# A change to a kernel

A Trainium2 kernel in raw Bass. Each change is traced through the code before it is run; then its result is given, and at the end why.

## The inputs

From the reference program:

~~~python
D_MODEL = 1024
BATCH = 1
SEQ = 256
DEPTH = 2
GRID_W = 64
CTX_LEN = 256
ROPE_BASE = 10000.0
EPS = 1e-6
N_MOD = 6
N_EVEN = (DEPTH + 1) // 2
N_ODD = DEPTH // 2
ATTN_BLK = 128
CONV_W = 4
CONV_PAD = (2, 1)
MLA_HEADS = 8
MLA_NOPE = 64
MLA_ROPE = 32
MLA_QK = MLA_NOPE + MLA_ROPE
MLA_V = 64
MLA_Q_RANK = 384
MLA_KV_RANK = 256
LRU_WIDTH = 512
LRU_BLOCKS = 8
LRU_BLOCK_DIM = LRU_WIDTH // LRU_BLOCKS
LRU_C = 8.0
AB_IN = MLA_Q_RANK + MLA_KV_RANK + MLA_ROPE + 2 * LRU_WIDTH
AB_OUT = MLA_HEADS * MLA_V + LRU_WIDTH
SWA_HEADS = 8
SWA_KV_HEADS = 2
SWA_HD = 64
WINDOW = 128
SSD_HEADS = 8
SSD_HD = 64
SSD_INNER = SSD_HEADS * SSD_HD
SSD_STATE = 128
SSD_GROUPS = 2
SSD_CHUNK = 128
SSD_CONV_DIM = SSD_INNER + 2 * SSD_GROUPS * SSD_STATE
CD_IN = SWA_HEADS * SWA_HD + 2 * SWA_KV_HEADS * SWA_HD + SSD_INNER + SSD_CONV_DIM + 2 * SSD_HEADS
CD_OUT = SWA_HEADS * SWA_HD + SSD_INNER
N_EXPERTS = 32
N_GROUPS = 4
EXPERTS_PER_GROUP = N_EXPERTS // N_GROUPS
TOP_K = 2
~~~

The reference program's inputs, by name, type and shape:

~~~text
x: float32 [1, 256, 1024]
c: float32 [1, 1024]
ctx: float32 [1, 256, 1024]
c_ctx: float32 [1024]
ada_w: float32 [2, 1024, 6144]
ada_b: float32 [2, 6144]
norm1_g: float32 [2, 1024]
norm2_g: float32 [2, 1024]
ab_w_in: float32 [1, 1024, 1696]
ab_w_out: float32 [1, 1024, 1024]
mla_q_norm_g: float32 [1, 384]
mla_w_q_up: float32 [1, 384, 768]
mla_kv_norm_g: float32 [1, 256]
mla_w_kv_up: float32 [1, 256, 1024]
mla_q_head_g: float32 [1, 96]
mla_k_head_g: float32 [1, 96]
lru_conv_w: float32 [1, 4, 512]
lru_conv_b: float32 [1, 512]
lru_w_a: float32 [1, 2, 8, 64, 64]
lru_b_a: float32 [1, 2, 512]
lru_w_x: float32 [1, 2, 8, 64, 64]
lru_b_x: float32 [1, 2, 512]
lru_lambda: float32 [1, 2, 512]
cd_w_in: float32 [1, 1024, 2320]
cd_w_out: float32 [1, 1024, 1024]
swa_q_head_g: float32 [1, 64]
swa_k_head_g: float32 [1, 64]
swa_sink: float32 [1, 8]
ssd_conv_w: float32 [1, 4, 1024]
ssd_conv_b: float32 [1, 1024]
ssd_a_log: float32 [1, 2, 8]
ssd_dt_bias: float32 [1, 2, 8]
ssd_d: float32 [1, 2, 8]
ssd_norm_g: float32 [1, 512]
router_w: float32 [1024, 32]
router_b: float32 [32]
moe_w_gate: float32 [2, 32, 1024, 512]
moe_w_up: float32 [2, 32, 1024, 512]
moe_w_down: float32 [2, 32, 512, 1024]
~~~

## The kernel

This version passes the check below. Parts that the changes do not touch are left out, as marked.

~~~python
import numpy as np
from contextlib import ExitStack
import concourse.bass as bass
from concourse import mybir
F32 = mybir.dt.float32
I32 = mybir.dt.int32
U32 = mybir.dt.uint32
ALU = mybir.AluOpType
ACT = mybir.ActivationFunctionType
AX = mybir.AxisListType
P = 128
D = 1024
KC = D // P
SEQ = 256
NT = 4
LT = SEQ // P
T = NT * P
NMOD = 6
EPS = 1e-6
BANK = 512
QR, KVR, RP = 384, 256, 32
NH, NOPE, QK, VD = 8, 64, 96, 64
LRU = 512
TM = QR + KVR + RP
HD = 64
KVH = 2
ST = 128
NE, NG, EPG, TOPK, DE = 32, 4, 8, 2, 512
MB = 32
MAXB = [(n * TOPK) // MB + NE for n in (2 * SEQ, SEQ)]
# ... lines 31 to 35 left out
        self.engine, self.sem, self.n = engine, sem, 0
    def step(self, ins):
        self.n += 1
        ins.then_inc(self.sem, 1)
        self.engine.wait_ge(self.sem, self.n)
# ... lines 41 to 45 left out
def cut(region, offset, *dims):
    n = int(np.prod(dims))
    flat = region[:, offset:offset + n]
    if len(dims) == 1:
        return flat
    names = "abcd"[:len(dims)]
    spec = f"p ({' '.join(names)}) -> p {' '.join(names)}"
    return flat.rearrange(spec, **{k: v for k, v in zip(names[1:], dims[1:])})
class Core:
    def __init__(self, nc, ctx, ins, outs):
# ... lines 56 to 59 left out
        self.ring = [sb("ring0", 12288), sb("ring1", 12288)]
        self.x_flat = sb("x", NT * D)
        self.h_flat = sb("h", NT * D)
        self.ht_flat = sb("ht", NT * D)
        self.scr = sb("scratch", 15360)
        self.x = cut(self.x_flat, 0, NT, D)
        self.h = cut(self.h_flat, 0, NT, D)
        self.ht = cut(self.ht_flat, 0, KC, T)
        self.ident = sb("ident", P)
# ... lines 69 to 74 left out
        self.ps = [ctx.enter_context(nc.psum_tensor(f"bank{b}", [P, BANK], F32)) for b in range(8)]
        self.mod = nc.dram_tensor("mod", [2, 2 * NMOD * D], F32).ap()
        self.sorted_out = nc.dram_tensor("sorted_out", [(MAXB[0] + 1) * MB, D], F32).ap()
        self.act_chain = Chain(nc.scalar, self.sem("act_chain"))
        self.dve_chain = Chain(nc.vector, self.sem("dve_chain"))
        self.pool_chain = Chain(nc.gpsimd, self.sem("pool_chain"))
        self.stage_sems = []
    def sem(self, name):
        self.n_sem += 1
        handle = self.nc.alloc_semaphore(name=f"{name}_{self.n_sem}")
        self.stage_sems.append(handle)
        return handle
    def done_semaphores(self, keep):
        done = [x for x in self.stage_sems if x not in keep]
        self.stage_sems = list(keep)
        return done
    def bank(self, b, *dims):
        return cut(self.ps[b], 0, *dims)
class Modulation:
    CH = NMOD * D // BANK
    Q = P // 32
# ... lines 96 to 99 left out
        self.ring = [cut(r, at, KC, BANK) for r, at in ring]
        self.scales = [a for a, (_, ch) in enumerate(self.chunks) if ch // 2 % 3 == 1]
        self.bias = tables[:, 0:self.n * P]
# ... lines 103 to 110 left out
        step, v = self.c.dve_chain.step, self.c.nc.vector
# ... lines 112 to 116 left out
        layer, ch = self.chunks[a]
# ... lines 118 to 143 left out
        last = v.tensor_tensor(part, self.c.ps[bank][:, 0:P], part, ALU.add)
# ... lines 145 to 172 left out
    streams = [(c.ident[:], i["ident"]), (c.x[:, 0:LT, :], i["x"].rearrange("b (t p) d -> p (b t) d", p=P)),
               (c.x[:, LT:NT, :], i["ctx"].rearrange("b (t p) d -> p (b t) d", p=P))]
# ... lines 175 to 177 left out
    product, row_done, stored = c.sem("ada_product"), c.sem("ada_row_done"), c.sem("mod_stored")
    with nc.Block() as block:
        @block.sync
        def _(sp):
            sp.dma_start(cond[:, 0, :], i["c"].rearrange("b (p k) -> p (b k)", k=KC)).then_inc(cond_in, 16)
            sp.dma_start(cond[:, 1, :], i["c_ctx"].rearrange("(p k) -> p k", k=KC)).then_inc(cond_in, 16)
            for a in range(md.n):
                if a >= len(md.ring):
                    sp.wait_ge(product, a - len(md.ring) + 1)
                md.load_weights(sp, a, w_in[a])
            sp.wait_ge(row_done, md.n)
            md.store(sp, stored)
            sp.wait_ge(stored, 16 * md.Q * len(md.segments))
        @block.gpsimd
        def _(pool):
            md.preset_tables(preset)
        @block.scalar
        def _(act):
            act.wait_ge(cond_in, 32)
            nc.scalar.activation(md.silu[:, :, :], cond[:, :, :], ACT.Silu).then_inc(cond_ready, 1)
            act.wait_ge(preset, 2)
            md.load_tables(act, tables_in)
            for dst, src in vectors + streams:
                act.dma_start(dst, src).then_inc(loaded, 16)
            act.wait_ge(tables_in, 16 * md.n_loads)
            act.wait_ge(loaded, n_setup)
        @block.tensor
        def _(pe):
            pe.wait_ge(columns, 1)
            for a in range(md.n):
                pe.wait_ge(w_in[a], 16)
                md.product(a, a).then_inc(product, 1)
            pe.wait_ge(loaded, n_setup)
            nc.tensor.transpose(c.ps[4][:, 0:49], ab, c.ident[0:49, 0:49])
            nc.tensor.transpose(c.ps[4][:, 64:108], cd, c.ident[0:44, 0:44]).then_inc(rows_t, 1)
        @block.vector
        def _(dve):
            dve.wait_ge(cond_ready, 1)
            md.spread_columns(columns)
            dve.wait_ge(tables_in, 16 * md.n_loads)
            for a in range(md.n):
                dve.wait_ge(product, a + 1)
                md.finish(a, a, row_done)
            dve.wait_ge(rows_t, 1)
            c.dve_chain.step(nc.vector.tensor_copy(c.cols_ab[:], c.ps[4][:, 0:49]))
            c.dve_chain.step(nc.vector.tensor_copy(c.cols_cd[:], c.ps[4][:, 64:108]))
def mod_row(c, stream, layer, slot, n=1):
    at = (layer * NMOD + slot) * D
    return c.mod[stream, at:at + n * D].partition_broadcast(P)
def norm_stage(c, layer, half, tiles, prefetch=None, at=0):
    nc = c.nc
    streams = sorted({t // LT for t in tiles})
    W = LT * P
    ss, eps = c.stat[:, 0:NT], c.stat[:, NT:NT + 1]
    modcol = cut(c.scr, at, 2, 2, KC)
    cols_in, eps_set, means, roots, scaled, turned, act_evicted, dve_evicted = (
        c.sem(x) for x in ("mod_columns_in", "eps_set", "square_means", "roots_ready", "rows_scaled", "x_turned", "ht_even", "ht_odd"))
    with nc.Block() as block:
        @block.sync
        def _(sp):
            row = (layer * NMOD + 3 * half) * D
            for s in streams:
                sp.dma_start(modcol[:, s], c.mod[s, row:row + 2 * D].rearrange("(a p k) -> p a k", a=2, k=KC)).then_inc(cols_in, 16)
            if prefetch:
                prefetch(sp)
        @block.scalar
        def _(act):
            for s in streams:
# ... lines 246 to 250 left out
                of_stream = ss[:, s * LT:(s + 1) * LT]
                nc.scalar.activation(of_stream, of_stream, ACT.Sqrt, bias=eps).then_inc(roots, 1)
            act.wait_ge(cols_in, 16 * len(streams))
            for s in streams:
                for b in (0, 2):
                    act.wait_ge(turned, 4 * s + b + 1)
                    for k in (2 * b, 2 * b + 1):
                        last = nc.scalar.activation(c.ht[:, k, s * W:(s + 1) * W], c.bank(4 + b, 2, W)[:, k % 2, :], ACT.Identity,
                                                    bias=modcol[:, s, 0, k:k + 1], scale=modcol[:, s, 1, k:k + 1])
                    last.then_inc(act_evicted, 1)
        @block.vector
        def _(dve):
            step, v = c.dve_chain.step, nc.vector
            v.memset(eps, EPS).then_inc(eps_set, 1)
            for s in streams:
                of_stream = ss[:, s * LT:(s + 1) * LT]
# ... lines 267 to 279 left out
        def _(pe):
            for s in streams:
                for b in range(4):
                    if s > 0:
                        pe.wait_ge((act_evicted, dve_evicted)[b % 2], 2 * (s - 1) + b // 2 + 1)
                    for t in range(s * LT, (s + 1) * LT):
                        pe.wait_ge(scaled, t + 1)
                        for k in (2 * b, 2 * b + 1):
                            last = nc.tensor.transpose(c.bank(4 + b, 2, LT, P)[:, k % 2, t % LT, :], c.h[:, t, k::KC], c.ident[:])
                    last.then_inc(turned, 1)
# ... lines 290 to 294 left out
    nc, step = c.nc, c.dve_chain.step
# ... lines 296 to 298 left out
    nc, step = c.nc, c.dve_chain.step
# ... lines 300 to 312 left out
def conv_channels(c, dst, src, m, w_cols, b_col, width, streams=2):
    nc, step = c.nc, c.dve_chain.step
    out, src = dst[:, m, :].rearrange("p (s t) -> p s t", s=2)[:, 0:streams], src[:, m, 0:streams]
# ... lines 316 to 322 left out
def head_norm(c, w, g, sq, ss, heads, width, mean_ready, root_ready, n):
    nc, step = c.nc, c.dve_chain.step
    step(nc.vector.tensor_tensor(sq, w, w, ALU.mult))
    step(nc.vector.tensor_reduce(ss, sq, AX.X, ALU.add))
    nc.vector.tensor_scalar(ss, ss, 1.0 / width, EPS, ALU.mult, ALU.add).then_inc(mean_ready, 1)
# ... lines 328 to 332 left out
    nc, step = c.nc, c.dve_chain.step
# ... lines 334 to 343 left out
class MixerAB:
    def __init__(self, c):
        self.tm = cut(c.scr, 0, NT, TM)
        self.xrp = cut(c.scr, 2688, 4, 2, SEQ + 4)
        self.gr = cut(c.scr, 4768, 4, T)
# ... lines 349 to 357 left out
        self.rope_flat = c.h_flat[:, o + 2 * QK:o + 2 * QK + 64]
        self.lam = c.scr[:, 15264:15272]
        self.sp = [c.scr[:, 15272 + 8 * j:15280 + 8 * j] for j in range(3)]
        self.qt = cut(c.ht_flat, 0, NH, T)
        self.wo = cut(c.ring[1], 0, KC, D)
        self.v = cut(c.ring[1], 10240, NT, NH * VD)
        self.junk = c.ring[1][:, 8192:8192 + QR]
        self.xc, a0, gi0, th0, b0, self.hs = (cut(c.ring[0], 2048 * j, 4, T) for j in range(6))
        a1, gi1 = (cut(c.h_flat, 2048 * j, 4, T) for j in range(2))
        th1 = cut(c.scr, 13216, 4, T)
# ... lines 368 to 374 stand in the diff
def project_lru_stage(c, m, w_in):
    nc, i = c.nc, c.i
    S = c.sem
    cb = c.cols_ab
    NB = 4
    units = [(0, j, m.xrp[:, j, :, 2:2 + SEQ]) for j in range(4)]
    units += [(1, t, m.tm[:, t, 0:QR]) for t in range(NT)]
    units += [(2, j, m.gr[:, j, :]) for j in range(4)]
    units += [(3, t, m.tm[:, t, QR:TM]) for t in range(NT)]
    by_vector = range(4, 12)
    product, out_a, out_v = S("proj_product"), S("proj_copied_act"), S("proj_copied_dve")
# ... lines 386 to 389 left out
        S(x) for x in ("log_a_ready", "tanh_ready", "a_ready", "root_in_ready", "root_ready", "lru_gate_gelu"))
# ... lines 391 to 395 left out
    def source(u):
        dst = units[u][2]
        src = c.ps[u % NB][:, 0:int(np.prod(dst.shape[1:]))]
        return src.rearrange("p (a b) -> p a b", b=dst.shape[2]) if len(dst.shape) == 3 else src
    with nc.Block() as block:
        @block.sync
        def _(sp):
            sp.wait_ge(zeroed, 1)
            for d in range(2):
                for g, name in enumerate(("lru_w_a", "lru_w_x")):
                    for half in range(2):
                        src = i[name][0, d].rearrange("(j two) r q -> two r j q", two=2)[half]
                        sp.dma_start(m.wg[64 * half:64 * half + 64, d, g, :, 64 * half:64 * half + 64], src).then_inc(gates_in, 16)
            sp.wait_ge(product, 4)
# ... lines 410 to 413 left out
        def _(pool):
            nc.gpsimd.memset(c.scr[:, 11168:11168 + 2048], 0.0).then_inc(zeroed, 1)
            zero_pads(c, m.xrp, 4)
            pool.sem_inc(pads, 1)
        @block.tensor
        def _(pe):
            def project(u):
# ... lines 421 to 432 left out
                last.then_inc(product, 1)
# ... lines 434 to 450 left out
        def _(act):
            def copy_out(u):
                act.wait_ge(product, u + 1)
                nc.scalar.activation(units[u][2], source(u), ACT.Copy).then_inc(out_a, 1)
# ... lines 455 to 458 left out
            for n in range(16):
# ... lines 460 to 462 left out
                nc.scalar.activation(m.lru[d][g][:, j, :], c.ps[4 + n % 4][:], ACT.Sigmoid, bias=cb[:, col:col + 1]).then_inc(gated, 1)
# ... lines 464 to 480 left out
        def _(dve):
# ... lines 482 to 496 left out
            def scan(d):
# ... lines 498 to 500 left out
                turn = slice(None, None, -1) if d else slice(None)
                for stream in (1, 0):
                    cols = slice(stream * SEQ, (stream + 1) * SEQ)
# ... lines 504 to 543 left out
    S = c.sem
    lat_sum, lat_mean, lat_root, lat_norm, lat_turned, cq_t, ckv_t = (
        S(x) for x in ("latent_sums", "latent_mean", "latent_root", "latent_normed", "latent_turned", "cq_turned_copied", "ckv_turned_copied"))
    up, up_out, mean_r, root_r, head_ready, head_turned, head_copied = (
        S(x) for x in ("up_product", "up_copied", "head_mean", "head_root", "head_ready", "head_turned", "head_t_copied"))
    small_in, preset, tables_in, columns = S("mla_small_in"), S("mod_tables_preset"), S("mod_tables_in"), S("cond_columns")
# ... lines 550 to 553 left out
    ss = c.stat[:, 8:16]
    rows = [w.rearrange("p (h f) -> p h f", h=NH) for w in m.work]
# ... lines 556 to 576 left out
        def _(pool):
            md.preset_tables(preset)
            pool.wait_ge(preset, 2)
            md.load_tables(pool, tables_in)
# ... lines 581 to 653 left out
            def root(n):
                act.wait_ge(mean_r, n + 1)
                nc.scalar.activation(ss, ss, ACT.Sqrt).then_inc(root_r, 1)
# ... lines 657 to 703 left out
def attention_stage(c, units, qt, kt, v_of, scale, dst_t, p, pt, width, sink=None, mask=None, sp_work=None, md=None):
# ... lines 705 to 707 left out
    scored, masked, nmax_r, exp_r, p_ready, turned, pt_ready, product, out_r = (
        c.sem(x) for x in ("scored", "masked", "negative_max", "exp_done", "probs_ready", "probs_turned", "probs_t_copied", "pv_product", "attn_copied"))
# ... lines 710 to 719 left out
    with nc.Block() as block:
# ... lines 721 to 738 left out
        def _(pool):
            if md:
                md.preset_tables(preset)
                pool.wait_ge(preset, 2)
                md.load_tables(pool, tables_in)
        @block.tensor
        def _(pe):
# ... lines 746 to 751 left out
            def turn(u):
                pe.wait_ge(p_ready, u + 1)
                if u >= 2:
                    pe.wait_ge(pt_ready, u - 1)
                for k in keys(u):
                    last = nc.tensor.transpose(c.bank(4 + u % 2, 4, P)[:, k, :], p[:, u % 4, k * P:(k + 1) * P], c.ident[:])
                last.then_inc(turned, 1)
            def values(j):
# ... lines 760 to 767 left out
                last.then_inc(product, 1)
            score(0)
            score(1)
            for j in range(pairs):
# ... lines 772 to 778 left out
                if j in ada_after:
# ... lines 780 to 785 left out
                    md.product(a, 7).then_inc(ada_product, 1)
            values(pairs - 1)
        @block.scalar
        def _(act):
            def exponential(u):
# ... lines 791 to 793 left out
                if u >= 4:
                    act.wait_ge(turned, u - 3)
                nc.scalar.activation(p[:, s, k0 * P:T], c.ps[s][:, k0 * P:T], ACT.Exp, bias=nm[s], scale=scale,
                                     accum_out=rs[s]).then_inc(exp_r, 1)
                if sink is not None:
                    nc.scalar.activation(es[s], nm[s], ACT.Exp, bias=sink[:, h:h + 1]).then_inc(den_r, 1)
            exponential(0)
            exponential(1)
            for u in range(n):
                act.wait_ge(turned, u + 1)
                if u >= 4:
                    act.wait_ge(product, u // 2 - 1)
# ... lines 806 to 810 left out
        def _(dve):
            step = c.dve_chain.step
            def maximum(u):
# ... lines 814 to 830 left out
                dve.sem_inc(nmax_r, 1)
            def copy_out(j):
                h, t, _ = units[2 * j]
                dve.wait_ge(product, j + 1)
# ... lines 835 to 839 left out
            for u in range(n):
# ... lines 841 to 847 left out
                nc.vector.tensor_scalar(p[:, u % 4, k0 * P:T], p[:, u % 4, k0 * P:T], den, None, ALU.mult).then_inc(p_ready, 1)
# ... lines 849 to 851 left out
                if u % 2 and j:
                    copy_out(j - 1)
                    if j - 1 in ada_after:
                        if ada_after[j - 1] == 0:
                            dve.wait_ge(tables_in, 16 * md.n_loads)
# ... lines 857 to 898 stand in the diff
    def __init__(self, c, layer):
        self.layer = layer
        self.nt = nt = NT if layer == 0 else LT
        self.small_in = c.sem("router_in")
        self.rows_in = c.sem("mod_rows_in")
        self.gu_in = [c.sem(f"gate_up_in{j}") for j in range(RING)]
        self.down_in = [c.sem(f"down_in{j}") for j in range(RING)]
        self.semaphores = [self.small_in, self.rows_in, *self.gu_in, *self.down_in]
# ... lines 907 to 912 left out
        self.before = cut(c.scr, 320, 2, P)
        o = 576
        n = NT * NE
        self.sc, self.bi, self.oh0, self.oh1, self.oh, self.rank, self.tmp = (cut(c.scr, o + j * n, NT, NE) for j in range(7))
# ... lines 917 to 930 left out
        self.prior, self.spare = c.scr[:, 1960:1992], c.scr[:, 1992:2024]
        self.nb_col, self.key_col, self.prior_col, self.e_col, self.place_col, self.back_col = (c.scr[:, j:j + 1] for j in range(1950, 1956))
        self.modcol = cut(c.scr, 1868, 2, 2, KC)
        self.stack = c.scr[:, 1900:1932]
        self.steps = c.scr[:, 1932:1932 + nt * P // MB]
        self.eps = c.scr[:, 1948:1949]
        self.part = c.scr[:, 2448:2448 + T]
        self.pairs = cut(c.scr, 2448, 2, nt, NE)
        self.over = cut(c.scr, 2448, NE, nt * P // MB)
        self.rows = [cut(c.scr, 15360 - 2 * D * (nt // LT - s), 2, D) for s in range(nt // LT)]
        self.cur = cut(c.scr, 2960, 2, nt)
        self.hit = cut(c.scr, 2448, 2, nt, MB)
        self.pick = cut(c.scr, 2704, nt, MB)
        self.xt = cut(c.scr, 576, KC, MB)
        self.sg = c.scr[:, 832:832 + P]
        self.hm = c.scr[:, 960:960 + P]
        self.hmt = cut(c.scr, 1088, DE // P, MB)
        self.yb = [c.scr[j * MB:(j + 1) * MB, 1216:1216 + D] for j in range(YB)]
        tails = [flat[:, 2 * D + k * D:2 * D + (k + 1) * D] for flat in (c.x_flat, c.h_flat) for k in range(2)]
        places = [[c.ht_flat[:, k * D:(k + 1) * D] for k in range(DE // P)], tails]
        self.spare_down = {RING + a: (place, c.sem(f"spare_down_in{a}")) for a, place in enumerate(places[:1 + layer])}
# ... lines 952 to 1001 stand in the diff
            act.wait_ge(logits, 1)
# ... lines 1003 to 1026 stand in the diff
                for t in range(s * LT, (s + 1) * LT):
                    last = nc.tensor.matmul(c.bank(1, 16, NE)[:, t, :], m.part[:, t * P:(t + 1) * P], m.stack, start=True, stop=True)
            last.then_inc(logits, 1)
# ... lines 1030 to 1038 left out
            nc.tensor.matmul(c.ps[5][0:NE, 0:1], m.ahead[0:NE, :], m.before[0:NE, 1, 0:1], start=True, stop=True).then_inc(load_ranks, 1)
            pe.wait_ge(placed, 1)
            nc.tensor.matmul(c.bank(6, 3, NE), m.before[0:NE, 1, :], m.sums[0:NE, :, :], start=True, stop=True).then_inc(sums_ready, 1)
# ... lines 1042 to 1062 stand in the diff
            go(v.memset(m.oh_and_none[:, nt, :], 0.0))
            go(v.tensor_scalar(m.steps, m.count[:, 0:nt * P // MB], float(MB), None, ALU.mult))
# ... lines 1065 to 1067 left out
            for e, key in enumerate((3.0 * BIGKEY, -2.0 * BIGKEY, 2.0 * BIGKEY, -BIGKEY, BIGKEY)[0:RING + len(m.spare_down)]):
                go(v.memset(m.prior[:, e:e + 1], key))
            wait()
# ... lines 1071 to 1076 stand in the diff
                for g in range(NG):
                    go(v.max(m.top[:, t, g, :], m.bi[:, t, g * EPG:(g + 1) * EPG]))
# ... lines 1079 to 1139 left out
def load_matrix(c, m, sp, e, j, name):
    at = slice(e, e + 1) if isinstance(e, int) else bass.ds(e, 1)
    if name == "moe_w_down":
        dst, src, done = m.down[j], c.i[name].rearrange("l e (p k) n -> l p e (k n)", k=DE // P), m.down_in[j]
    else:
        dst, src, done = m.gu[j][:, int(name == "moe_w_up")], c.i[name].rearrange("l e (p k) n -> l p e (k n)", k=KC), m.gu_in[j]
    sp.dma_start(dst.rearrange("p k n -> p (k n)"), src[m.layer][:, at, :].rearrange("p e n -> p (e n)")).then_inc(done, 16)
def load_spare_down(c, m, sp, e):
    src = c.i["moe_w_down"].rearrange("l e (p k) n -> l e p (k n)", k=DE // P)[m.layer, e]
    place, done = m.spare_down[e]
    for half in range(2):
# ... lines 1151 to 1155 left out
        sp.dma_start(dst, src[:, lo * D:hi * D]).then_inc(done, 16)
# ... lines 1157 to 1162 left out
def load_rows(c, m, sp):
    for s in range(m.nt // LT):
        sp.dma_start(m.rows[s].rearrange("p a b -> p (a b)"), mod_row(c, s, m.layer, 3, 2)).then_inc(m.rows_in, 16)
# ... lines 1166 to 1170 left out
def experts_stage(c, m, used=()):
    nc, nt = c.nc, m.nt
    S = c.sem
    gathered, xt_ready, gu_product, silu_r, hm_ready, hmt_ready, y_product, y_copied = (
        S(x) for x in ("rows_gathered", "rows_turned", "gate_up_product", "silu_ready", "hidden_ready", "hidden_turned",
                       "down_product", "block_out_copied"))
# ... lines 1177 to 1212 left out
            def _(pool):
                nc.clear_and_free_semaphores(list(used))
# ... lines 1215 to 1313 left out
def combine_stage(c, m, layer, tiles, out=None):
    nc = c.nc
    gate_in, gathered, added = c.sem("moe_gate_in"), [c.sem(f"rows_gathered{t}") for t in tiles], c.sem("rows_added")
    stored = c.sem("out_stored")
    streams = sorted({t // LT for t in tiles})
    with nc.Block() as block:
        @block.sync
        def _(sp):
            for s in streams:
                sp.dma_start(m.gate[:, s, :], mod_row(c, s, layer, 5)).then_inc(gate_in, 16)
            if out is not None:
                for t in tiles:
                    sp.wait_ge(added, t + 1)
                    sp.dma_start(out[0, t * P:(t + 1) * P, :], c.x[:, t, :]).then_inc(stored, 16)
                sp.wait_ge(stored, 16 * len(tiles))
        @block.gpsimd
        def _(pool):
            for t in tiles:
                for k in range(TOPK):
                    pool.indirect_dma_start(m.pair[:, t, k, :], None, c.sorted_out,
                                            bass.IndirectOffsetOnAxis(ap=c.slot[:, k * NT + t:k * NT + t + 1], axis=0)
                                            ).then_inc(gathered[t], 16)
        @block.vector
        def _(dve):
            step = c.dve_chain.step
            dve.wait_ge(gate_in, 16 * len(streams))
            for t in tiles:
                dve.wait_ge(gathered[t], 32)
                y0, y1 = m.pair[:, t, 0, :], m.pair[:, t, 1, :]
                step(nc.vector.tensor_scalar(y0, y0, c.wsel[:, t:t + 1], None, ALU.mult))
                step(nc.vector.scalar_tensor_tensor(y0, y1, c.wsel[:, NT + t:NT + t + 1], y0, ALU.mult, ALU.add))
                step(nc.vector.tensor_tensor(y0, y0, m.gate[:, t // LT, :], ALU.mult))
                nc.vector.tensor_tensor(c.x[:, t, :], c.x[:, t, :], y0, ALU.add).then_inc(added, 1)
def combine_norm_stage(c, m, tiles, prefetch):
    nc = c.nc
    S = c.sem
    streams = sorted({t // LT for t in tiles})
    W = LT * P
    ss, eps = c.stat[:, 0:NT], c.stat[:, NT:NT + 1]
    modcol = cut(c.scr, 2 * D, 2, 2, KC)
    gate_in, gathered, weighed, added = S("moe_gate_in"), [S(f"rows_gathered{t}") for t in tiles], S("first_rows_weighed"), S("rows_added")
    cols_in, eps_set, means, roots, scaled, turned, act_evicted, dve_evicted = (
        S(x) for x in ("mod_columns_in", "eps_set", "square_means", "roots_ready", "rows_scaled", "x_turned", "ht_even", "ht_odd"))
    with nc.Block() as block:
        @block.sync
        def _(sp):
            for s in streams:
                sp.dma_start(m.gate[:, s, :], mod_row(c, s, m.layer, 5)).then_inc(gate_in, 16)
            row = (m.layer + 1) * NMOD * D
            for s in streams:
                sp.dma_start(modcol[:, s], c.mod[s, row:row + 2 * D].rearrange("(a p k) -> p a k", a=2, k=KC)).then_inc(cols_in, 16)
            for t in tiles:
                sp.wait_ge(gathered[t], 32)
            prefetch(sp)
        @block.gpsimd
        def _(pool):
            for t in tiles:
                for k in range(TOPK):
                    pool.indirect_dma_start(m.pair[:, t, k, :], None, c.sorted_out,
                                            bass.IndirectOffsetOnAxis(ap=c.slot[:, k * NT + t:k * NT + t + 1], axis=0)
                                            ).then_inc(gathered[t], 16)
# ... lines 1375 to 1382 left out
            def root(s):
                if s == 0:
                    act.wait_ge(eps_set, 1)
                act.wait_ge(means, (s + 1) * LT)
                of_stream = ss[:, s * LT:(s + 1) * LT]
                nc.scalar.activation(of_stream, of_stream, ACT.Sqrt, bias=eps).then_inc(roots, 1)
            def evict(s):
                for b in (0, 2):
                    act.wait_ge(turned, 4 * s + b + 1)
                    for k in (2 * b, 2 * b + 1):
                        last = nc.scalar.activation(c.ht[:, k, s * W:(s + 1) * W], c.bank(4 + b, 2, W)[:, k % 2, :], ACT.Identity,
                                                    bias=modcol[:, s, 0, k:k + 1], scale=modcol[:, s, 1, k:k + 1])
                    last.then_inc(act_evicted, 1)
# ... lines 1396 to 1411 left out
            def add(t):
                dve.wait_ge(weighed, t + 1)
                y0, y1 = m.pair[:, t, 0, :], m.pair[:, t, 1, :]
                step(v.scalar_tensor_tensor(y0, y1, c.wsel[:, NT + t:NT + t + 1], y0, ALU.mult, ALU.add))
                step(v.tensor_tensor(y0, y0, m.gate[:, t // LT, :], ALU.mult))
                v.tensor_tensor(c.x[:, t, :], c.x[:, t, :], y0, ALU.add).then_inc(added, 1)
            def scale(s):
                of_stream = ss[:, s * LT:(s + 1) * LT]
                dve.wait_ge(roots, s + 1)
                step(v.reciprocal(of_stream, of_stream))
                for t in range(s * LT, (s + 1) * LT):
                    v.tensor_scalar(c.h[:, t, :], c.x[:, t, :], ss[:, t:t + 1], None, ALU.mult).then_inc(scaled, 1)
            def evict(s):
                for b in (1, 3):
                    dve.wait_ge(turned, 4 * s + b + 1)
                    for k in (2 * b, 2 * b + 1):
                        last = v.tensor_scalar(c.ht[:, k, s * W:(s + 1) * W], c.bank(4 + b, 2, W)[:, k % 2, :],
                                               modcol[:, s, 1, k:k + 1], modcol[:, s, 0, k:k + 1], ALU.mult, ALU.add)
                    last.then_inc(dve_evicted, 1)
# ... lines 1431 to 1442 left out
        def _(pe):
            for s in streams:
                for b in range(4):
                    if s > 0:
                        pe.wait_ge((act_evicted, dve_evicted)[b % 2], 2 * (s - 1) + b // 2 + 1)
                    for t in range(s * LT, (s + 1) * LT):
                        pe.wait_ge(scaled, t + 1)
                        for k in (2 * b, 2 * b + 1):
                            last = nc.tensor.transpose(c.bank(4 + b, 2, LT, P)[:, k % 2, t % LT, :], c.h[:, t, k::KC], c.ident[:])
                    last.then_inc(turned, 1)
# ... lines 1453 to 1465 left out
        self.y_t = cut(c.scr, 10432, 4, SEQ)
        self.tri = cut(c.scr, 11456, 4, 2 * P)
        self.y, self.sq = (cut(c.ring[1], at, 4, SEQ) for at in (9216, 10240))
        self.root = c.ring[1][:, 11264:11264 + SEQ]
        self.ones, self.eps, self.d_col = c.scr[:, 14912:15040], c.scr[:, 15040:15041], c.scr[:, 15041:15045]
# ... lines 1471 to 1475 left out
        self.alog, self.bias = c.scr[:, o + 272:o + 288], c.scr[:, o + 288:o + 304]
# ... lines 1477 to 1481 left out
        self.sp = [cut(c.scr, o + 128 + 64 * j, NT, 2 * SH) for j in range(3)]
# ... lines 1483 to 1490 left out
        self.wo = cut(c.ring[1], 0, KC, D)
        self.p = cut(c.ring[1], 8192, 4, T)
        self.pt = cut(c.ring[1], 10240, 4, 4, P)
        self.attn_t = cut(c.ht_flat, 0, 4, SEQ)
# ... lines 1495 to 1498 left out
    src, at = c.i["cd_w_in"].rearrange("o (p k) n -> p (o k) n", k=KC), 0
    for c0, cols in CHUNKS_CD[ch]:
        sp.dma_start(w[:, :, at:at + cols], src[:, :, c0:c0 + cols]).then_inc(w_in[ch % 3], 16)
        at += cols
def project_ssd_stage(c, m, w_in, used):
    nc, i = c.nc, c.i
    S = c.sem
    QUERY, XBC, GATE = 4, 6, 14
    units = [(0, t) for t in range(NT)] + [(1, t) for t in range(LT)] + [(2 + j // 4, j) for j in range(8)] + [(4, j) for j in range(4)]
    weights_in = [32, 16, 16, 48, 32]
    steps_in, side = S("ssd_steps_in"), S("cd_small_in")
    product, out_v, out_a, pads = S("proj_product"), S("proj_copied_dve"), S("proj_copied_act"), S("pads_zeroed")
    conv_r, u_ready, dt_e, dt_exp, a_exp, a_ready = S("conv_ready"), S("u_ready"), S("dt_ready"), S("dt_exp"), S("a_exp"), S("a_ready")
    xs_turned, xs_copied, cum_r, gram, gram_out, row_r, e_in, e_exp, m_ready, y_part, y_done = (
        S(x) for x in ("xs_turned", "xs_copied", "cumulated", "cb_product", "cb_masked", "row_broadcast", "exponent_ready", "decay_ready",
                       "mixer_ready", "pair_done", "y_done"))
# ... lines 1515 to 1518 left out
        S(x) for x in ("head_mean", "head_root", "head_ready", "head_turned", "head_t_copied", "queries_copied"))
    ss_k, ss_q = c.stat[:, 16:16 + NT * KVH], c.stat[:, 16 + NT * KVH:16 + NT * KVH + LT * NH]
    ss = c.stat[:, 16:16 + NT * KVH + LT * NH]
# ... lines 1522 to 1544 left out
    with nc.Block() as block:
# ... lines 1546 to 1561 left out
        def _(pool):
            zero_pads(c, m.xbp, 8)
            pool.sem_inc(pads, 1)
            nc.gpsimd.memset(m.ones, 1.0).then_inc(consts, 1)
            nc.gpsimd.memset(m.eps, EPS).then_inc(consts, 1)
            nc.clear_and_free_semaphores(used)
# ... lines 1568 to 1680 left out
        def _(act):
# ... lines 1682 to 1712 left out
            def copy_heads(b):
                act.wait_ge(head_turned, b + 1)
                src = c.bank(5, 4, P)[0:HD]
                if b < 2:
                    dst = m.kt[0:HD, :, 2 * b * P:(2 * b + 2) * P].rearrange("p h (t n) -> p t h n", t=2)
                    src = src.rearrange("p (t h) n -> p t h n", t=2)
# ... lines 1719 to 1736 left out
        def _(dve):
# ... lines 1738 to 1775 left out
            def norm_keys():
# ... lines 1777 to 1784 left out
                dve.sem_inc(head_ready, 1)
# ... lines 1786 to 1788 left out
            def turn_queries(t):
                turn_pairs(q_rows[:, t * NH:(t + 1) * NH], t, NH)
                dve.sem_inc(head_ready, 1)
            between = (square_queries, None, norm_keys, scale_queries, lambda: turn_queries(0), lambda: turn_queries(1), None, None)
            square_keys()
            for j in range(8):
                dve.wait_ge(out_a, j + 1)
                conv_channels(c, m.u, m.xbp, j, [c.cols_cd[:, 8 * w + j:8 * w + j + 1] for w in range(4)], c.cols_cd[:, 32 + j:33 + j], 4, wide(j))
                dve.sem_inc(conv_r, 1)
# ... lines 1798 to 1808 left out
            for i_g, g in enumerate((1, 0)):
# ... lines 1810 to 1814 left out
                c.dve_chain.wait()
                dve.sem_inc(gram_out, 1)
# ... lines 1817 to 1847 left out
            c.dve_chain.wait()
def program(nc, ins, outs):
    with ExitStack() as ctx:
# ... lines 1851 to 1854 left out
        last = Modulation(c, [(1, 6, Modulation.CH)], [(c.ring[0], j * KC * BANK) for j in range(3)],
                          c.ring[1][:, 8192:9216], c.ring[1][:, 9216:10240])
        first_stage(c, first)
        everyone = range(NT)
        mo = MoE(c, 0)
        m = MixerAB(c)
        w_in = [c.sem(f"ab_w_in{j}") for j in range(3)]
# ... lines 1862 to 1864 left out
        norm_stage(c, 0, 0, everyone, first_chunks)
        project_lru_stage(c, m, w_in)
        mla_stage(c, m, late)
        wo_in, zeros, cleared = c.sem("ab_wo_in"), c.sem("zeros_ready"), c.sem("spare_blocks_cleared")
# ... lines 1869 to 1875 stand in the diff
            for r in parts:
                n = min(P, rows - r)
                pool.dma_start(c.sorted_out[r:r + n, :], none[0:n, :]).then_inc(cleared, 16)
            pool.wait_ge(cleared, 16 * len(parts))
        units = [(h, t, 0 if t < LT else LT) for t in everyone for h in range(NH)]
        attention_stage(c, units, m.qt, lambda h: m.kt[:, h, :], lambda h, k: m.v[:, k, h * VD:(h + 1) * VD],
                        QK ** -0.5, m.attn_t, m.p, m.pt, QK, sp_work=loads, md=last)
        def first_weights(sp):
# ... lines 1884 to 1893 stand in the diff
            for ch in range(3):
                load_cd_chunk(c, sp, w_in, ch)
        combine_norm_stage(c, mo, everyone, first_chunks)
        mo = MoE(c, 1)
        m = MixerCD(c)
        project_ssd_stage(c, m, w_in, c.done_semaphores([*w_in, *mo.semaphores]))
        wo_in = c.sem("cd_wo_in")
        def loads(sp):
            sp.dma_start(m.wo, ins["cd_w_out"].rearrange("o (k p) n -> p (o k) n", p=P)).then_inc(wo_in, 16)
            load_expert(c, mo, sp, 0, 0)
            load_matrix(c, mo, sp, 2, 2, "moe_w_gate")
            load_spare_down(c, mo, sp, RING + 1)
            sp.wait_ge(wo_in, 16)
        units = [(h, t, 0) for t in range(LT) for h in range(NH)]
        attention_stage(c, units, m.qt, lambda h: m.kt[:, h // (NH // KVH), :],
                        lambda h, k: m.kv[:, k, KVH * HD + h // (NH // KVH) * HD:KVH * HD + (h // (NH // KVH) + 1) * HD],
                        HD ** -0.5, m.attn_t, m.p, m.pt, HD, sink=m.sink, mask=lambda t: (1 - t, m.far[:, t, :]), sp_work=loads)
# ... lines 1911 to 1918 stand in the diff
          "mla_w_q_up", "mla_kv_norm_g", "mla_w_kv_up", "mla_q_head_g", "mla_k_head_g", "lru_conv_w", "lru_conv_b",
          "lru_w_a", "lru_b_a", "lru_w_x", "lru_b_x", "lru_lambda", "cd_w_in", "cd_w_out", "swa_q_head_g",
          "swa_k_head_g", "swa_sink", "ssd_conv_w", "ssd_conv_b", "ssd_a_log", "ssd_dt_bias", "ssd_d", "ssd_norm_g",
          "router_w", "router_b", "moe_w_gate", "moe_w_up", "moe_w_down"]
def shape_constants():
# ... lines 1924 to 1933 left out
    one, none = np.ones((P, P), f), np.zeros((P, P), f)
# ... lines 1935 to 1953 left out
~~~

## The check

Each version is built for the chip and then run in the instruction-level simulator with its race detector on. The run must end, and the outputs must be finite and agree with the reference within bounds. A version can fail by a data race, a semaphore race, a deadlock, NaN or inf, wrong values, a read of memory that it has not written, or a refusal by the build. The simulator fills memory that was never written with NaN and refuses most reads of bytes that still belong to an earlier tile. The race detector takes semaphore waits and drains, with what follows from them, as order. Queue order serves between TensorE's matmuls and transposes, except in the row-tile case below; on another engine it does not order a compute instruction's write after an earlier compute instruction's read, whatever the distance. It also counts as data races, when nothing orders them, two engines on one PSUM bank and 32-partition quadrant, reads included; two matmuls from different row tiles of one tiling mode into one bank and quadrant; and two Pool instructions in which different Q7 cores both read or both write the same 16 partitions, the cores being counted from each operand's start partition. A wait on an engine's compute instruction covers its earlier compute instructions. Most reads of SBUF or PSUM bytes last written under another tensor's name are refused, padding included.

## Change 1, to the kernel above

~~~diff
--- before.py
+++ after.py
@@ -368,7 +368,7 @@
         self.lru = [(a0, gi0, th0, b0, self.hs), (a1, gi1, th1, self.xc, th1)]
         self.work = [c.scr[:, 2688 + j * NH * QK:2688 + (j + 1) * NH * QK] for j in range(2)]
         self.sq = c.ring[1][:, 8704:8704 + NH * QK]
-        self.attn_t = cut(c.h_flat, 0, 4, T)
+        self.attn_t = cut(c.scr, 6816, 4, T)
         self.p = cut(c.scr, 2688, 4, T)
         self.pt = cut(c.h_flat, 2048, 4, 4, P)
 CHUNKS_AB = [(TM, LRU), (0, QR), (TM + LRU, LRU), (QR, KVR + RP)]
@@ -857,42 +857,6 @@
                         dve.wait_ge(ada_product, ada_after[j - 1] + 1)
                         md.finish(ada_after[j - 1], 7, ada_done)
             copy_out(pairs - 1)
-def output_stage(c, layer, tiles, wo, halves, free, sp_work=None, pool_work=None):
-    nc = c.nc
-    gate_in, product, taken = c.sem("out_gate_in"), c.sem("out_product"), c.sem("out_added")
-    gates = [c.scr[:, free + s * D:free + (s + 1) * D] for s in range(2)]
-    tmp = c.scr[:, free + 2 * D:free + 2 * D + BANK]
-    streams = sorted({t // LT for t in tiles})
-    units = [(t, q) for t in tiles for q in range(2)]
-    with nc.Block() as block:
-        @block.sync
-        def _(sp):
-            for s in streams:
-                sp.dma_start(gates[s], mod_row(c, s, layer, 2)).then_inc(gate_in, 16)
-            if sp_work:
-                sp_work(sp)
-        if pool_work:
-            @block.gpsimd
-            def _(pool):
-                pool_work(pool)
-        @block.tensor
-        def _(pe):
-            for u, (t, q) in enumerate(units):
-                if u >= 4:
-                    pe.wait_ge(taken, u - 3)
-                for k in range(KC):
-                    src = halves[k // 4][:, k % 4, t * P:(t + 1) * P]
-                    last = nc.tensor.matmul(c.ps[u % 4][:], src, wo[:, k, q * BANK:(q + 1) * BANK], start=k == 0, stop=k == KC - 1)
-                last.then_inc(product, 1)
-        @block.vector
-        def _(dve):
-            dve.wait_ge(gate_in, 16 * len(streams))
-            for u, (t, q) in enumerate(units):
-                dve.wait_ge(product, u + 1)
-                cols = slice(q * BANK, (q + 1) * BANK)
-                c.dve_chain.step(nc.vector.tensor_tensor(tmp, c.ps[u % 4][:], gates[t // LT][:, cols], ALU.mult))
-                c.dve_chain.step(nc.vector.tensor_tensor(c.x[:, t, cols], c.x[:, t, cols], tmp, ALU.add))
-                dve.sem_inc(taken, 1)
 RING = 3
 YB = 4
 class MoE:
@@ -952,50 +916,69 @@
         self.semaphores += [done for _, done in self.spare_down.values()]
         self.pair = cut(c.scr, 4096, NT, 2, D)
         self.gate = cut(c.scr, 0, 2, D)
-def front_stage(c, m, tiles):
+def output_front_stage(c, m, tiles, wo, halves, gates_at, tmp_at, sp_work, pool_work=None):
     nc, nt = c.nc, m.nt
     S = c.sem
-    cols_in, eps_set, means, roots, scaled, turned, ht_ready, h_ready = (
-        S(x) for x in ("mod_columns_in", "eps_set", "square_means", "roots_ready", "rows_scaled", "x_turned", "ht_ready", "h_ready"))
+    gate_in, product, taken = S("out_gate_in"), S("out_product"), S("out_added")
+    cols_in, eps_set, means, roots, scaled, turned, ht_ready, ht_odd, h_ready = (
+        S(x) for x in ("mod_columns_in", "eps_set", "square_means", "roots_ready", "rows_scaled", "x_turned", "ht_ready", "ht_odd", "h_ready"))
     part_logits, part_copied, logits, scored, chosen, ranked, stacked = (
         S(x) for x in ("part_logits", "part_copied", "router_logits", "router_scores", "experts_chosen", "ranks", "ident_stacked"))
     compared, load_ranks, placed, sums_ready = (S(x) for x in ("loads_compared", "load_ranks", "experts_placed", "places_summed"))
     streams = range(nt // LT)
+    last_stream = nt // LT - 1
     ss = c.stat[:, 0:NT]
     W = LT * P
+    gates = [c.scr[:, gates_at + s * D:gates_at + (s + 1) * D] for s in streams]
+    tmp = c.scr[:, tmp_at:tmp_at + BANK]
+    units = [(t, q) for t in tiles for q in range(2)]
     def spread(ap, n):
         return ap.unsqueeze(len(ap.shape)).to_broadcast([*ap.shape, n])
     with nc.Block() as block:
         @block.sync
         def _(sp):
+            for s in streams:
+                sp.dma_start(gates[s], mod_row(c, s, m.layer, 2)).then_inc(gate_in, 16)
             at = (m.layer * NMOD + 3) * D
             for s in streams:
                 sp.dma_start(m.modcol[:, s], c.mod[s, at:at + 2 * D].rearrange("(a p k) -> p a k", a=2, k=KC)).then_inc(cols_in, 16)
             load_router(c, m, sp)
+            sp_work(sp)
+            sp.wait_ge(product, len(units))
             load_gate_up(c, m, sp, 1, 1)
-            load_matrix(c, m, sp, 2, 2, "moe_w_gate" if m.layer == 0 else "moe_w_up")
+            sp.wait_ge(taken, len(units))
+            if m.layer == 0:
+                load_matrix(c, m, sp, 2, 2, "moe_w_gate")
+            load_matrix(c, m, sp, 2, 2, "moe_w_up")
             sp.wait_ge(h_ready, nt)
             load_matrix(c, m, sp, 2, 2, "moe_w_down")
             sp.wait_ge(part_logits, len(streams))
             load_spare_down(c, m, sp, RING)
+        if pool_work:
+            @block.gpsimd
+            def _(pool):
+                pool_work(pool)
         @block.scalar
         def _(act):
-            for s in streams:
-                for t in range(s * LT, (s + 1) * LT):
-                    nc.scalar.activation(c.h[:, t, :], c.x[:, t, :], ACT.Square, scale=D ** -0.5, accum_out=ss[:, t:t + 1]).then_inc(means, 1)
-                if s == 0:
-                    act.wait_ge(eps_set, 1)
-                act.wait_ge(means, (s + 1) * LT)
-                of_stream = ss[:, s * LT:(s + 1) * LT]
-                nc.scalar.activation(of_stream, of_stream, ACT.Sqrt, bias=m.eps).then_inc(roots, 1)
-            act.wait_ge(cols_in, 16 * len(streams))
-            for s in streams:
-                for b in range(4):
+            def root(t):
+                act.wait_ge(taken, 2 * t + 2)
+                nc.scalar.activation(c.h[:, t, :], c.x[:, t, :], ACT.Square, scale=D ** -0.5, accum_out=ss[:, t:t + 1]).then_inc(means, 1)
+                act.wait_ge(means, t + 1)
+                nc.scalar.activation(ss[:, t:t + 1], ss[:, t:t + 1], ACT.Sqrt, bias=m.eps).then_inc(roots, 1)
+            def evict(s, banks):
+                for b in banks:
                     act.wait_ge(turned, 4 * s + b + 1)
                     for k in (2 * b, 2 * b + 1):
                         last = nc.scalar.activation(c.ht[:, k, s * W:(s + 1) * W], c.bank(4 + b, 2, W)[:, k % 2, :], ACT.Identity,
                                                     bias=m.modcol[:, s, 0, k:k + 1], scale=m.modcol[:, s, 1, k:k + 1])
                     last.then_inc(ht_ready, 1)
+            act.wait_ge(eps_set, 1)
+            act.wait_ge(cols_in, 16 * len(streams))
+            for t in tiles:
+                root(t)
+                if t == LT:
+                    evict(0, range(4))
+            evict(last_stream, (0, 2))
             for s in streams:
                 act.wait_ge(part_logits, s + 1)
                 nc.scalar.activation(m.part[:, s * W:(s + 1) * W], c.ps[3 * s][:, 0:W], ACT.Copy).then_inc(part_copied, 1)
@@ -1003,24 +986,47 @@
             nc.scalar.activation(m.sc[:, 0:nt, :], c.bank(1, 16, NE)[:, 0:nt, :], ACT.Sigmoid).then_inc(scored, 1)
         @block.tensor
         def _(pe):
-            for s in streams:
+            def project(u):
+                t, q = units[u]
+                if u >= 4:
+                    pe.wait_ge(taken, u - 3)
+                for k in range(KC):
+                    src = halves[k // 4][:, k % 4, t * P:(t + 1) * P]
+                    last = nc.tensor.matmul(c.ps[u % 4][:], src, wo[:, k, q * BANK:(q + 1) * BANK], start=k == 0, stop=k == KC - 1)
+                last.then_inc(product, 1)
+            def turn(t):
+                s = t // LT
+                pe.wait_ge(scaled, t + 1)
                 for b in range(4):
-                    if s > 0:
+                    if s > 0 and t % LT == 0:
                         pe.wait_ge(ht_ready, 4 * (s - 1) + b + 1)
-                    for t in range(s * LT, (s + 1) * LT):
-                        pe.wait_ge(scaled, t + 1)
-                        for k in (2 * b, 2 * b + 1):
-                            last = nc.tensor.transpose(c.bank(4 + b, 2, LT, P)[:, k % 2, t % LT, :], c.h[:, t, k::KC], c.ident[:])
-                    last.then_inc(turned, 1)
-            pe.wait_ge(m.small_in, 64)
-            for s in streams:
-                pe.wait_ge(ht_ready, 4 * s + 4)
+                    for k in (2 * b, 2 * b + 1):
+                        last = nc.tensor.transpose(c.bank(4 + b, 2, LT, P)[:, k % 2, t % LT, :], c.h[:, t, k::KC], c.ident[:])
+                    if t % LT == LT - 1:
+                        last.then_inc(turned, 1)
+            def part_product(s):
+                if s == last_stream:
+                    pe.wait_ge(ht_ready, 4 * s + 2)
+                    pe.wait_ge(ht_odd, 2)
+                else:
+                    pe.wait_ge(ht_ready, 4 * s + 4)
+                pe.wait_ge(taken, len(units) if s else 2 * nt - 3)
                 for i in range(KC // CB):
                     for q in range(CB):
                         k = q * (KC // CB) + i
                         last = nc.tensor.matmul(c.ps[3 * s][MB * q:MB * q + MB, 0:W], m.rw[:, k, :], c.ht[:, k, s * W:(s + 1) * W],
                                                 start=i == 0, stop=i == KC // CB - 1)
                 last.then_inc(part_logits, 1)
+            for t in tiles:
+                project(2 * t)
+                project(2 * t + 1)
+                if t:
+                    turn(t - 1)
+            pe.wait_ge(m.small_in, 64)
+            for s in range(last_stream):
+                part_product(s)
+            turn(nt - 1)
+            part_product(last_stream)
             pe.wait_ge(stacked, 1)
             for s in streams:
                 pe.wait_ge(part_copied, s + 1)
@@ -1042,21 +1048,24 @@
         @block.vector
         def _(dve):
             step, go, wait, v = c.dve_chain.step, c.dve_chain.go, c.dve_chain.wait, nc.vector
+            def add(u):
+                t, q = units[u]
+                dve.wait_ge(product, u + 1)
+                cols = slice(q * BANK, (q + 1) * BANK)
+                step(v.tensor_tensor(tmp, c.ps[u % 4][:], gates[t // LT][:, cols], ALU.mult))
+                step(v.tensor_tensor(c.x[:, t, cols], c.x[:, t, cols], tmp, ALU.add))
+                dve.sem_inc(taken, 1)
+            def scale(t):
+                dve.wait_ge(roots, t + 1)
+                step(v.reciprocal(ss[:, t:t + 1], ss[:, t:t + 1]))
+                v.tensor_scalar(c.h[:, t, :], c.x[:, t, :], ss[:, t:t + 1], None, ALU.mult).then_inc(scaled, 1)
+            def rows(t):
+                g = m.rows[t // LT]
+                dve.wait_ge(turned, 4 * (t // LT) + 4)
+                step(v.tensor_tensor(c.h[:, t, :], c.h[:, t, :], g[:, 1, :], ALU.mult))
+                v.tensor_tensor(c.h[:, t, :], c.h[:, t, :], g[:, 0, :], ALU.add).then_inc(h_ready, 1)
             v.memset(m.eps, EPS).then_inc(eps_set, 1)
             v.tensor_reduce(m.stack, c.ident[:].rearrange("p (q e) -> p e q", e=MB), AX.X, ALU.add).then_inc(stacked, 1)
-            for s in streams:
-                of_stream = ss[:, s * LT:(s + 1) * LT]
-                dve.wait_ge(roots, s + 1)
-                step(v.reciprocal(of_stream, of_stream))
-                for t in range(s * LT, (s + 1) * LT):
-                    v.tensor_scalar(c.h[:, t, :], c.x[:, t, :], ss[:, t:t + 1], None, ALU.mult).then_inc(scaled, 1)
-            dve.wait_ge(m.rows_in, 16 * len(streams))
-            for t in tiles:
-                g = m.rows[t // LT]
-                if t % LT == 0:
-                    dve.wait_ge(turned, 4 * (t // LT) + 4)
-                step(v.tensor_tensor(c.h[:, t, :], c.h[:, t, :], g[:, 1, :], ALU.mult))
-                v.tensor_tensor(c.h[:, t, :], c.h[:, t, :], g[:, 0, :], ALU.add).then_inc(h_ready, 1)
             dve.wait_ge(m.small_in, 64)
             go(v.memset(m.gs[:, :, :], -BIG))
             go(v.memset(m.zero, 0.0))
@@ -1071,6 +1080,27 @@
             for row, col in ((m.prior, m.prior_col), (m.count, m.e_col)):
                 step(v.tensor_tensor(m.spare[0:NE, :], row[0:NE, :], c.ident[0:NE, 0:NE], ALU.mult))
                 step(v.tensor_reduce(col[0:NE], m.spare[0:NE, :], AX.X, ALU.add))
+            dve.wait_ge(gate_in, 16 * len(streams))
+            for t in tiles:
+                add(2 * t)
+                if t:
+                    scale(t - 1)
+                if t == NT - 1:
+                    dve.wait_ge(m.rows_in, 16 * len(streams))
+                    rows(0)
+                    rows(1)
+                add(2 * t + 1)
+            scale(nt - 1)
+            dve.wait_ge(cols_in, 16 * len(streams))
+            for b in (1, 3):
+                dve.wait_ge(turned, 4 * last_stream + b + 1)
+                for k in (2 * b, 2 * b + 1):
+                    last = v.tensor_scalar(c.ht[:, k, last_stream * W:nt * P], c.bank(4 + b, 2, W)[:, k % 2, :],
+                                           m.modcol[:, last_stream, 1, k:k + 1], m.modcol[:, last_stream, 0, k:k + 1], ALU.mult, ALU.add)
+                last.then_inc(ht_odd, 1)
+            dve.wait_ge(m.rows_in, 16 * len(streams))
+            rows(nt - 2)
+            rows(nt - 1)
             dve.wait_ge(scored, 1)
             step(v.tensor_tensor(m.bi[:, 0:nt, :], m.sc[:, 0:nt, :], m.rb.unsqueeze(1).to_broadcast([P, nt, NE]), ALU.add))
             for t in range(nt):
@@ -1869,7 +1899,7 @@
         def loads(sp):
             sp.dma_start(m.wo, ins["ab_w_out"].rearrange("o (k p) n -> p (o k) n", p=P)).then_inc(wo_in, 16)
         def clear_spare_blocks(pool):
-            none, rows = c.h_flat[:, 3072:3072 + D], c.sorted_out.shape[0]
+            none, rows = c.scr[:, 3584:3584 + D], c.sorted_out.shape[0]
             nc.gpsimd.memset(none, 0.0).then_inc(zeros, 1)
             pool.wait_ge(zeros, 1)
             parts = range(NE * MB, rows, P)
@@ -1884,10 +1914,8 @@
             load_rows(c, mo, sp)
             load_expert(c, mo, sp, 0, 0)
             load_matrix(c, mo, sp, 1, 1, "moe_w_down")
-            load_matrix(c, mo, sp, 2, 2, "moe_w_up")
-        output_stage(c, 0, everyone, m.wo, (m.attn_t, m.gr), 0, first_weights, clear_spare_blocks)
         used = c.done_semaphores(mo.semaphores)
-        front_stage(c, mo, everyone)
+        output_front_stage(c, mo, everyone, m.wo, (m.attn_t, m.gr), 9216, 3072, first_weights, clear_spare_blocks)
         experts_stage(c, mo, used)
         w_in = [c.sem(f"cd_w_in{j}") for j in range(3)]
         def first_chunks(sp):
@@ -1911,8 +1939,7 @@
         def first_weights(sp):
             load_rows(c, mo, sp)
             load_matrix(c, mo, sp, 1, 1, "moe_w_down")
-        output_stage(c, 1, range(LT), m.wo, (m.attn_t, m.y_t), 0, first_weights)
-        front_stage(c, mo, range(LT))
+        output_front_stage(c, mo, range(LT), m.wo, (m.attn_t, m.y_t), 9216, 8192, first_weights)
         experts_stage(c, mo)
         combine_stage(c, mo, 1, range(LT), outs["out"])
 INPUTS = ["x", "c", "ctx", "c_ctx", "ada_w", "ada_b", "norm1_g", "norm2_g", "ab_w_in", "ab_w_out", "mla_q_norm_g",
~~~

### Trace

1. The hunks, in order.
 - `attn_t` of MixerAB moves from `c.h_flat` 0..2048 to `c.scr` 6816..8864.
 - `output_stage` is removed, with its gates, its tmp and the block end after it.
 - `front_stage` becomes `output_front_stage`: gates at `gates_at`, tmp at `tmp_at`, semaphores `gate_in`, `product`, `taken`, `ht_odd`, and a new SP load order plus `pool_work`.
 - ACT: `root(t)` works per tile, and `evict` is split.
 - PE: `project` (banks 0-3), `turn` (banks 4-7), `part_product` (banks 0 and 3).
 - DVE: `add`, `scale`, `rows`, and a split eviction with `ht_odd`.
 - `program`: `none` moves from `c.h_flat` 3072..4096 to `c.scr` 3584..4608. The slot-2 "moe_w_up" load leaves `first_weights`. Call constants are 9216/3072 for layer 0 and 9216/8192 for layer 1.

2. Scratch map, layer 0. `gr` is 4768..6816 and `attn_t` 6816..8864. Gates are 9216..11264, since `streams` is 0 and 1. `tmp` is 3072..3584 and `none` 3584..4608. `rows` are 11264..13312 and 13312..15360. The printed MoE tables end at 2968 (`cur` is 2960 plus 8). None of these overlap each other. The lines that place `m.kt` are left out, so `attn_t` against `kt` during attention cannot be settled here.

3. Scratch map, layer 1. `streams` has one entry, so the gate is 9216..10240. `tmp` is 8192..8704, `y_t` 10432..11456 and `rows` 13312..15360. `attn_t` is `ht_flat` 0..1024, and `c.ht` k=0 and k=1 overlap it. Does eviction overwrite `attn_t` early? `evict(0, (0, 2))` waits for `turned`, which is raised only at t=1, in `turn(1)`. PE issues that after `project(3)`, and the Trainium skill's TensorE page says matmuls complete in program order. The DVE eviction waits for `turned` too. Closed.

4. PE, ACT and DVE by hand, layer 0, 8 units.
 - PE: project 0,1; project 2,3; turn 0; project 4,5; turn 1; project 6,7; turn 2; then `part_product(0)`, turn 3 and `part_product(1)`.
 - `project(4)` waits `taken` 1.
 - ACT `root(0)` waits `taken` 2, and `root(2)` waits 6 before `evict(0)`.
 - DVE at t=1: add 2, scale 0, add 3. At t=3: add 6, scale 2, `rows(0)`, `rows(1)`, add 7.
 - `rows(0)` needs `turned` 4, from `turn(1)`, which needs `scaled` 2. DVE gave that at t=2.
 - `turn(2)` needs `ht_ready` 1..4 from `evict(0)`, which needs `turned` 1..4. `scale(2)` needs `roots` 3, which ACT produces before `evict(0)`.
 No cycle is found.

5. Is PSUM shared while it is still being read? `part_product(0)` writes bank 0, last used by unit 4, and it waits `taken` 2*4-3 = 5. For s=1, bank 3 was used by unit 7 and the wait is 8. In layer 1 bank 0 was used by unit 0 and the wait is 1. Router logits in bank 1 come later; in layer 1 `turn(1)` has waited `scaled` 2, which `scale(1)` gives after `add(3)`. On the last stream, ACT reads banks 4 and 6 while DVE reads banks 5 and 7. Closed.

6. `c.h` rows. The ACT Square writes `h[t]`, then `roots` orders DVE `scale(t)`. `turn(t)` waits `scaled`. `rows(t)` rewrites `h[t]` after `turned`. The old `attn_t` and `none` in `h_flat` would have collided with these writes, and both moved away. `used` is computed before the merged stage creates its semaphores, so the later clear does not touch them. Closed.

7. Where is expert slot 2? The lines defining `gu` and `down` are left out, but printed lines pin them down. One expert needs 2*8*512 = 8192 columns for gate and up plus 4*1024 = 4096 for down, 12288 in all. `ring0` and `ring1` hold exactly one each. x, h and ht are live in this stage and each hold only 4096. `scr` is 15360 wide with tables up to 2968, so a slot of 12288 fits at 3072..15360.

8. Which part holds the gate matrix? "down" waits `h_ready`, after the last read of `rows`, so down is the last 4096 columns, 11264..15360, where layer 0's `rows` sit. In the version that passes, slot 2's "up" was loaded during `output_stage`, while `gr` at 4768..6816 was being read. It must therefore be the half clear of `gr`, 7168..11264, which matches `int(name == "moe_w_up")` selecting index 1. The gate half is 3072..7168. Layer 1 agrees: its gate half is loaded already during attention, and the call puts `tmp` at 8192 and the gates at 9216, all in the up half.

9. SP in layer 0 runs `sp.wait_ge(taken, len(units))` and then `load_matrix(c, m, sp, 2, 2, "moe_w_gate")`, writing 3072..7168. `taken` 8 covers the DVE use of `tmp` and gates and, through `product`, PE's reads of `gr` and `attn_t`. The up load over 7168..11264 is ordered the same way. Those readers are closed.

10. Does the same write meet `none` at 3584..4608? `clear_spare_blocks` runs on Pool in the same block. It memsets `none`, waits `zeros`, then issues DMAs with source `none[0:n, :]`. `sorted_out` has (64+1)*32 = 2080 rows, and from row 1024 in steps of 128 there are 9 DMAs. Their completions raise `cleared`, and only `pool.wait_ge(cleared, 16 * len(parts))` waits for it.

11. Does anything carry that order to SP? Up to the gate load SP waits for `product` and `taken`, plus whatever the unprinted loader helpers might contain. `product` comes from PE and `taken` from DVE. In the printed lines of the stage PE, ACT and DVE never wait on `zeros` or `cleared`, and Pool waits on nothing from them. No happens-before edge joins the nine reads (or the memset) and the write. Before the change `none` was in `h_flat` and the clear ended with `output_stage`'s block, before the slot-2 gate load. The removed block took that order with it. The Trainium skill's DMA page says nothing orders DMAs except their completion semaphore, so the Pool queue being quick gives no protection.

12. In layer 1 `pool_work` is None, so the conflict is only in layer 0. Finite results are likely in practice, since eight projected units take longer than small zero stores, but the race detector counts missing order.

13. Weighing: banks, counts and the wait graph close. The fault is the SP gate-weight DMA into `scr` 3072..7168 against Pool's zero-source DMAs from 3584..4608, unordered on every schedule. The offset rests on a derivation (steps 7 and 8) from the printed load order rather than a printed definition. The forecast is a data race.

Verdict before the run: it fails with a data race (chance of passing: 10 in 100).

### Result

The version failed with a data race.

~~~text
RaceCondition: Single-core race (core 0)
WRITE(sb_scratch) without proper synchronization with prior op READ(sb_scratch) that updates spare_blocks_cleared_83 to 128, but this WRITE only waited on spare_blocks_cleared_83 >= 0. Both are SDMA packets (numbered per (queue, engine) ring, over the whole run, in the order their producers registered them): prior is packets on SWDGE queue 0 (qPoolDynamic) engines 0,1,2,3,4,5,6,7,8,9,10,11,12,13,14,15 (#31 on engine 0); current is packets on HWDGE queue of SP (qSPDynamicHW) engines 0,1,2,3,4,5,6,7,8,9,10,11,12,13,14,15 (#78 on engine 0): different DMA queues, and nothing but a waited semaphore [cut]
Prior Instruction I-3222 :  PL DMACopy out=[dt.float32@sorted_out_set+1966080:[[1024, 128], [1, 1024]]] in=[dt.float32@sb_scratch_set+3584:[[15360, 128], [1, 1024]]] queue=qPoolDynamic mode=Copy oob_is_err=True cce_op=AluOpType.bypass single_packet=False ant_dge_precooked=False  update:S[spare_blocks_cleared_83]+=16
Current Instruction I-3204 :  SP DMACopy wait:S[out_added_105]>=8 out=[dt.float32@sb_scratch_set+3072:[[15360, 128], [1, 4096]]] in=[dt.float32@in_moe_w_gate_set+1048576:[[4096, 128], [1, 4096]]] queue=qSPDynamicHW mode=Copy oob_is_err=True cce_op=AluOpType.bypass single_packet=False ant_dge_precooked=True  update:S[gate_up_in2_22]+=16
~~~

## Trying a fix

Steps 10 and 11 found it. I-3222, the Pool's eighth clear, reads scratch from 3584 and takes `spare_blocks_cleared_83` to 128; I-3204, SP's gate load, writes from 3072 having waited only `out_added_105` >= 8. SP needs all nine completions, 144.

~~~diff
--- before.py
+++ after.py
@@ -1915,4 +1915,5 @@
             load_expert(c, mo, sp, 0, 0)
             load_matrix(c, mo, sp, 1, 1, "moe_w_down")
+            sp.wait_ge(cleared, 16 * len(range(NE * MB, c.sorted_out.shape[0], P)))
         used = c.done_semaphores(mo.semaphores)
         output_front_stage(c, mo, everyone, m.wo, (m.attn_t, m.gr), 9216, 3072, first_weights, clear_spare_blocks)
~~~

Layer 0's `first_weights` now ends by waiting `cleared` at 16 * 9 = 144, so every read of `none`, and its memset through `zeros`, precedes slot 2's load. The Pool's clears wait on no other engine, so no cycle arises. `used` clears the semaphore only in the next stage. The other slot-2 writes have counted waits; a fault hidden later in the left-out lines remains the risk. Chance of passing: 88 in 100.

The patched version passed the check.

The run confirms that a wait for 144 removes the race; the patched version was not run on a chip. It cures the fault and keeps the merged stage, but orders more than needed: `load_gate_up(c, m, sp, 1, 1)`, whose place in `ring1` is inferred because the definition of `gu` is left out, now waits for the clears too. In the cause, "having waited only" is false: SP had also passed `sp.wait_ge(product, len(units))`, which covers none of Pool's reads.

## Why change 1 failed

The rule comes from the DMA page of the Trainium skill: across queues, being issued earlier does not order DMAs; a waited completion semaphore does. Before the change `none` lay in `h_flat`, and the clear ended with `output_stage`'s block, ahead of the block with the gate load. A chip lacks that order too, so spare rows could receive weights, or a late memset could destroy weights.

The trace in hindsight. Steps 10 and 11 decided it. The message confirms the gate half that steps 7 and 8 derived without the left-out definitions: it does start at 3072 and spans 4096 columns.

Step 11 puts the rule of the DMA page too widely: within one queue of one DMA engine, a later packet's write does come after an earlier packet's read. The two DMAs here are on different queues, so the step's conclusion holds.

Step 6 cleared `used` for the merged stage's own semaphores only; `zeros` and `cleared`, made earlier, are on that list. The patched version leaves them there and passes: both are waited for in the merged stage's block, and the list is cleared in `experts_stage`, which follows it. The pass closes the trace's doubt about `kt` in step 2. Step 12's claim that finite results are likely is a guess, not run.

To carry over. When two blocks are merged, check each order that only the block's end carried over to another engine: here a Pool-side wait on `cleared` did not order SP's weight load over the buffer the stores still read.
